# A change to a kernel

A Trainium2 kernel in Tile for eight cores. Each change is traced through the code before it is run; then its result is given, and at the end why.

## The inputs

From the reference program:

~~~python
D_MODEL = 1024
BATCH = 1
SEQ = 1024
DEPTH = 1
N_META = 16
ATTN_HEADS = 8
HEAD_DIM = D_MODEL // 16
D_ATTN = ATTN_HEADS * HEAD_DIM
CONV_GROUPS = 8
D_CONV = D_MODEL // 2
CONV_WIDTH = 3
D_MIX = D_ATTN + D_CONV
Q_BLOCK = 128
EPS = 1e-6
SPLIT_SIZES = (D_ATTN, D_ATTN, D_ATTN, ATTN_HEADS, D_ATTN, D_CONV, D_CONV, D_CONV, D_CONV)
D_IN = sum(SPLIT_SIZES)
SPLIT_POINTS = tuple(int(s) for s in np.cumsum(SPLIT_SIZES)[:-1])
kernel_name = "hymba_fox_shortconv_hybrid"
_drawn_inputs = setup_float32
def setup_float32(seed: int = 0) -> dict:
    key = jax.random.key(0)
    ks = jax.random.split(key, 10)
    f32 = jnp.float32
    x = jax.random.normal(ks[0], (BATCH, SEQ, D_MODEL), f32)
    meta = jax.random.normal(ks[1], (N_META, D_MODEL), f32)
    norm_g = 1.0 + 0.02 * jax.random.normal(ks[2], (DEPTH, D_MODEL), f32)
    w_in = jax.random.normal(ks[3], (DEPTH, D_MODEL, D_IN), f32) * D_MODEL ** -0.5
    b_f = jax.random.uniform(ks[4], (DEPTH, ATTN_HEADS), f32, minval=1.0, maxval=5.0)
    conv_w = jax.random.normal(ks[5], (DEPTH, CONV_WIDTH, D_CONV), f32) * CONV_WIDTH ** -0.5
    attn_norm_g = 1.0 + 0.02 * jax.random.normal(ks[6], (DEPTH, D_ATTN), f32)
    conv_norm_g = 1.0 + 0.02 * jax.random.normal(ks[7], (DEPTH, D_CONV), f32)
    w_out = jax.random.normal(ks[8], (DEPTH, D_MIX, D_MODEL), f32) * D_MIX ** -0.5
    final_norm_g = 1.0 + 0.02 * jax.random.normal(ks[9], (D_MODEL,), f32)
    return {"x": x, "meta": meta, "norm_g": norm_g, "w_in": w_in, "b_f": b_f,
            "conv_w": conv_w, "attn_norm_g": attn_norm_g, "conv_norm_g": conv_norm_g,
            "w_out": w_out, "final_norm_g": final_norm_g}
def setup_float32(seed=0):
    import zlib
    import numpy as np
    out = dict(_drawn_inputs(seed))
    spreads = {}
    factors = {'norm_g': 2.755, 'attn_norm_g': 7.539, 'conv_norm_g': 8.0, 'final_norm_g': 2.846}
    for name, (base, spread) in spreads.items():
        noise = np.random.default_rng([zlib.crc32(name.encode()), seed]).standard_normal(out[name].shape)
        drawn = base * np.exp(spread * noise) if base else spread * noise
        out[name] = __import__('jax').numpy.asarray(drawn.astype(out[name].dtype))
    for name, factor in factors.items():
        out[name] = (out[name] * factor).astype(out[name].dtype)
    return out
def setup_inputs():
    return {k: jnp.asarray(v).astype(jnp.bfloat16) for k, v in setup_float32(0).items()}
~~~

## The kernel

This version passes the check below.

~~~python
import numpy as np
import concourse.bass as bass
from concourse import mybir
from concourse.libnrt import PhysicalAddress, get_dma_mask_from_physical, logical_to_physical_core_id
BF = mybir.dt.bfloat16
F32 = mybir.dt.float32
ALU = mybir.AluOpType
AF = mybir.ActivationFunctionType
EPS = 1e-6
NCH = 4
CW = 256
NT = 8
def input_shard_spec():
    return {}
def _phys(arm):
    first = arm.logical - arm.logical % 8
    return [logical_to_physical_core_id(first + d, arm.node_id_4, trn_type="TRN2") for d in range(8)]
def _spread(me, phys, per):
    taken = 0
    out = [0] * 8
    order = sorted(range(8), key=lambda d: bin(get_dma_mask_from_physical(me, phys[d])).count("1"))
    for d in order:
        free = get_dma_mask_from_physical(me, phys[d]) & ~taken
        mine = [e for e in range(16) if free >> e & 1][:per]
        assert len(mine) == per
        out[d] = sum(1 << e for e in mine)
        taken |= out[d]
    return out
def _xfer(src, dst, phys, mask, sem):
    pa = PhysicalAddress.from_phys(phys)
    return bass.RemoteDMATransfer(
        dma_engine_mask=mask,
        srcs=[src],
        dsts=[bass.Dst(dst, rid=pa.rid, pnc=pa.pnc, write_sem=sem.sem)],
        alu_op=0,
    )
def kernel(tc, ins, outs):
    nc = tc.nc
    x, meta, w_in, w_out, out = ins["x"], ins["meta"], ins["w_in"], ins["w_out"], outs[0]
    nc.scalar.preload_act_table_set("natural_log_exp_and_others")
    pid = nc.sync.partition_id()
    eye = np.eye(128, dtype=np.float32)
    tri = np.triu(np.ones((128, 128), np.float32))
    far = np.triu(np.full((128, 128), 1e30, np.float32), 1)
    blk = np.zeros((128, 128), np.float32)
    blk[64:, 64:] = 1.0 / 64
    sel = (np.arange(128)[:, None] % 32 == np.arange(128)[None, :] % 32).astype(np.float32)
    eye_d = nc.inline_tensor(eye)
    consts = nc.inline_tensor(np.concatenate([tri, far, blk, sel], axis=1))
    with (
        tc.sbuf_pool(name="sb", bufs=1) as sb,
        tc.sbuf_pool(name="wk", bufs=2) as wk,
        tc.psum_pool(name="pst", bufs=2) as pst,
        tc.psum_pool(name="psp", bufs=2) as psp,
        tc.psum_pool(name="pss", bufs=2) as pss,
        tc.psum_pool(name="psm", bufs=2) as psm,
    ):
        xm = sb.tile([128, 1024], BF, name="xm")
        xc_ = [sb.tile([128, 2, 1024], BF, name=f"x{c}") for c in range(NCH)]
        W = sb.tile([128, 8, 514], BF, name="W")
        cst = sb.tile([128, 512], F32, name="cst")
        eyef = sb.tile([128, 128], F32, name="eyef")
        gn = sb.tile([128, 128], BF, name="gn")
        gcol = sb.tile([128, 8], F32, name="gcol")
        bfb = sb.tile([128, 1], BF, name="bfb")
        gv = sb.tile([128, 1], BF, name="gv")
        cw = sb.tile([128, 3], BF, name="cw")
        wo = sb.tile([128, 8, 1024], BF, name="wo")
        xr = sb.tile([128, NCH, 256], BF, name="xr")
        fg = sb.tile([128, 256], BF, name="fg")
        def ld_x(c):
            nc.sync.dma_start(out=xc_[c][:], in_=x[0, 256 * c:256 * c + 256, :].rearrange("(t p) n -> p t n", p=128))
        def ld_w(slot, base):
            nc.sync.dma_start(
                out=W[:, :, 64 * slot:64 * slot + 64],
                in_=w_in[0, :, bass.ds(pid * 64 + base, 64)].rearrange("(k p) n -> p k n", p=128),
            )
        nc.vector.memset(xm[:], 0.0)
        nc.vector.memset(gn[:], 0.0)
        nc.sync.dma_start(out=xc_[0][:, 0, :], in_=x[0, 0:128, :])
        nc.scalar.dma_start(out=xc_[0][:, 1, :], in_=x[0, 128:256, :])
        nc.scalar.dma_start(out=eyef[:], in_=eye_d[:, :])
        nc.scalar.dma_start(out=gn[0:8, :], in_=ins["norm_g"][0].rearrange("(k p) -> k p", p=128))
        nc.scalar.dma_start(out=xm[0:16, :], in_=meta[:, :])
        for slot, base in ((0, 512), (1, 2568), (2, 0), (3, 3080), (7, 1024)):
            ld_w(slot, base)
        nc.sync.dma_start(out=W[:, :, 512:513], in_=w_in[0, :, bass.ds(pid + 1536, 1)].rearrange("(k p) o -> p k o", p=128))
        nc.sync.dma_start(out=bfb[:], in_=ins["b_f"][0:1, bass.ds(pid, 1)].partition_broadcast(128).rearrange("p a o -> p (a o)"))
        nc.sync.dma_start(out=cst[:], in_=consts[:, :])
        nc.sync.dma_start(out=cw[64:128, :], in_=ins["conv_w"][0, :, bass.ds(pid * 64, 64)].rearrange("w c -> c w"))
        ld_w(6, 2056)
        ld_x(1)
        for slot, base in ((4, 1544), (5, 3592)):
            ld_w(slot, base)
        nc.sync.dma_start(out=gv[0:64, :], in_=ins["attn_norm_g"][0:1, bass.ds(pid * 64, 64)].rearrange("o c -> c o"))
        nc.sync.dma_start(out=gv[64:128, :], in_=ins["conv_norm_g"][0:1, bass.ds(pid * 64, 64)].rearrange("o c -> c o"))
        ld_x(2)
        ld_x(3)
        nc.sync.dma_start(out=wo[0:64, :, :], in_=w_out[0, 0:512, :].rearrange("(r p) n -> p r n", p=64))
        nc.sync.dma_start(out=wo[64:128, :, :], in_=w_out[0, 512:1024, :].rearrange("(r p) n -> p r n", p=64))
        for j in range(4):
            nc.sync.dma_start(
                out=xr[32 * j:32 * j + 32, :, :],
                in_=x[0, :, 256 * j:256 * j + 256].rearrange("(c r w) n -> r w c n", c=NCH, r=8)[bass.ds(pid, 1)].rearrange("o w c n -> (o w) c n"),
            )
            nc.sync.dma_start(out=fg[32 * j:32 * j + 32, :], in_=ins["final_norm_g"][256 * j:256 * j + 256].partition_broadcast(32))
        eyeb = sb.tile([128, 128], BF, name="eyeb")
        blkb = sb.tile([128, 128], BF, name="blkb")
        trib = sb.tile([128, 128], BF, name="trib")
        lfh = sb.tile([128, 9], BF, name="lfh")
        lfl = sb.tile([128, 9], BF, name="lfl")
        epsc = sb.tile([128, 1], F32, name="epsc")
        onec = sb.tile([128, 1], F32, name="onec")
        zeroc = sb.tile([128, 1], F32, name="zeroc")
        gvf = sb.tile([128, 1], F32, name="gvf")
        cwf = sb.tile([128, 3], F32, name="cwf")
        bff = sb.tile([128, 1], F32, name="bff")
        nc.vector.memset(epsc[:], EPS)
        nc.vector.memset(onec[:], 1.0)
        nc.vector.memset(zeroc[:], 0.0)
        nc.vector.tensor_copy(eyeb[:], eyef[:])
        TRI, FAR, SEL = cst[:, 0:128], cst[:, 128:256], cst[:, 384:512]
        uT = sb.tile([128, 8, 1040], BF, name="uT")
        kg = sb.tile([128, 1040], BF, name="kg")
        qz = sb.tile([128, 1024], BF, name="qz")
        pT = sb.tile([128, 1040], F32, name="pT")
        vn = sb.tile([128, 8, 64], BF, name="vn")
        vm = sb.tile([128, 64], BF, name="vm")
        lf = sb.tile([128, 9], F32, name="lf")
        cb = sb.tile([128, 1040], F32, name="cb")
        sz = sb.tile([128, 1024], BF, name="sz")
        yo2 = [sb.tile([128, 128], BF, name=f"yo{i}") for i in range(2)]
        sq2 = [sb.tile([128, CW], BF, name=f"sq{i}") for i in range(2)]
        mixs = [sb.tile([128, CW], BF, name=f"mix{c}") for c in range(NCH)]
        ma = [sb.tile([128, 8, 32], BF, name=f"ma{c}") for c in range(NCH)]
        ob = [sb.tile([128, 8, 256], BF, name=f"ob{c}") for c in range(NCH)]
        nc.gpsimd.memset(qz[:], 0.0)
        nc.gpsimd.memset(vm[:], 0.0)
        for t in yo2 + sq2:
            nc.gpsimd.memset(t[:], 0.0)
        def g_fold(eng, s0, s1):
            for k in range(8):
                e1 = 64 * s1 + (s1 == 8)
                eng.tensor_scalar(W[:, k, 64 * s0:e1], W[:, k, 64 * s0:e1], gcol[:, k:k + 1], None, ALU.mult)
        gt = psm.tile([128, 128], BF, name="gt", tag="pm")
        nc.tensor.transpose(gt[:], gn[:], eyeb[:])
        nc.vector.tensor_copy(gcol[:], gt[:, 0:8])
        def late_consts():
            nc.vector.tensor_copy(trib[:], TRI)
            nc.vector.tensor_copy(blkb[:], cst[:, 256:384])
            nc.vector.tensor_copy(gvf[:], gv[:])
            nc.vector.tensor_copy(cwf[64:128], cw[64:128])
            nc.vector.tensor_copy(bff[:], bfb[:])
        def evac_tp(dst, src, eng):
            if eng == 0:
                nc.vector.tensor_copy(dst, src)
            else:
                nc.scalar.copy(dst, src)
        def norm(srcs, sq_dve=()):
            n = len(srcs)
            ssq = wk.tile([128, 3], F32, name="ssq")
            rs = wk.tile([128, 3], F32, name="rs")
            junk = wk.tile([128, 1024], BF, name="junk")
            us = []
            for i, src in enumerate(srcs):
                if i in sq_dve:
                    junk2 = wk.tile([128, 1024], BF, name="junk2")
                    nc.vector.tensor_tensor_reduce(junk2[:], src, src, 1.0, 0.0, ALU.mult, ALU.add, ssq[:, i:i + 1])
                else:
                    nc.scalar.activation(junk[:], src, AF.Square, accum_out=ssq[:, i:i + 1])
            nc.scalar.activation(rs[:, 0:n], ssq[:, 0:n], AF.Ln, scale=1.0 / 1024, bias=epsc[:])
            nc.scalar.activation(rs[:, 0:n], rs[:, 0:n], AF.Exp, scale=-0.5)
            for i, src in enumerate(srcs):
                u = wk.tile([128, 1024], BF, name="u", bufs=5)
                nc.vector.tensor_scalar(u[:], src, rs[:, i:i + 1], None, ALU.mult)
                us.append(u)
            return us
        def transp(u, col0, ncol, eng):
            tp = pst.tile([128, 8, 128], BF, name="tp")
            for k in range(8):
                nc.tensor.transpose(tp[:, k, :], u[:, 128 * k:128 * k + 128], eyeb[:])
            evac_tp(uT[:, :, col0:col0 + ncol], tp[:, :, 0:ncol], eng)
        def project(s0, c0, n):
            ps = psp.tile([128, 272], F32, name="pj")
            for k in range(8):
                nc.tensor.matmul(ps[:, 0:n], lhsT=W[:, k, 64 * s0:64 * s0 + 128], rhs=uT[:, k, c0:c0 + n], start=k == 0, stop=k == 7)
            return ps
        H = slice(64, 128)
        st = {}
        def span(c):
            return (0, 272) if c == 0 else (16 + 256 * c, 256)
        def G1(c):
            c0, n = span(c)
            ps = project(0, c0, n)
            nc.scalar.copy(kg[:, c0:c0 + n], ps[:, 0:n])
        def G2(c):
            c0, n = span(c)
            x0 = 16 + 256 * c
            o = x0 - c0
            ps = project(2, c0, n)
            nc.scalar.activation(qz[0:64, 256 * c:256 * c + 256], ps[0:64, o:o + 256], AF.Copy, scale=-0.125)
            nc.vector.tensor_tensor(pT[H, c0:c0 + n], ps[H, 0:n], kg[H, c0:c0 + n], ALU.mult)
            t1 = wk.tile([128, CW], F32, name="t1")
            nc.vector.tensor_scalar(t1[H], pT[H, x0:x0 + 256], cwf[H, 2:3], None, ALU.mult)
            nc.vector.scalar_tensor_tensor(t1[H], pT[H, x0 - 1:x0 + 255], cwf[H, 1:2], t1[H], ALU.mult, ALU.add)
            nc.vector.scalar_tensor_tensor(t1[H], pT[H, x0 - 2:x0 + 254], cwf[H, 0:1], t1[H], ALU.mult, ALU.add)
            st["t1", c] = t1
        def V(c):
            tiles = ([-1] if c == 0 else []) + [2 * c, 2 * c + 1]
            m = len(tiles)
            ps = psp.tile([128, 272], F32, name="pj")
            for t, j in enumerate(tiles):
                c0 = 0 if j < 0 else 16 + 128 * j
                for k in range(8):
                    nc.tensor.matmul(ps[:, 65 * t:65 * t + 65], lhsT=uT[:, k, c0:c0 + 128], rhs=W[:, k, 448:513], start=k == 0, stop=k == 7)
            p3 = ps[:, 0:65 * m].rearrange("p (t n) -> p t n", n=65)
            if c == 0:
                nc.vector.tensor_copy(vm[0:16, :], ps[0:16, 0:64])
            nc.vector.tensor_copy(vn[:, 2 * c:2 * c + 2, :], p3[:, m - 2:m, 0:64])
            z = wk.tile([128, 3], F32, name="fz")
            a = wk.tile([128, 3], F32, name="fa")
            mn = wk.tile([128, 3], F32, name="fm")
            nc.vector.tensor_scalar(z[:, 0:m].unsqueeze(2), p3[:, :, 64:65], bff[:], None, ALU.add)
            nc.vector.tensor_scalar(mn[:, 0:m], z[:, 0:m], 0.0, None, ALU.min)
            nc.vector.scalar_tensor_tensor(a[:, 0:m], mn[:, 0:m], 2.0, z[:, 0:m], ALU.mult, ALU.subtract)
            nc.scalar.activation(a[:, 0:m], a[:, 0:m], AF.Exp)
            nc.scalar.activation(a[:, 0:m], a[:, 0:m], AF.Ln, bias=onec[:])
            l0 = tiles[0] + 1
            nc.vector.tensor_tensor(lf[:, l0:l0 + m], mn[:, 0:m], a[:, 0:m], ALU.subtract)
            nc.vector.tensor_copy(lfh[:, l0:l0 + m], lf[:, l0:l0 + m])
            nc.vector.tensor_tensor(lfl[:, l0:l0 + m], lf[:, l0:l0 + m], lfh[:, l0:l0 + m], ALU.subtract)
        def CS(c):
            for j in ([-1] if c == 0 else []) + [2 * c, 2 * c + 1]:
                c0, n = (0, 16) if j < 0 else (16 + 128 * j, 128)
                ps = psm.tile([128, 256], F32, name="pm", tag="pm")
                nc.tensor.matmul(ps[:, 0:n], lhsT=lfh[:, j + 1:j + 2].broadcast_to([128, 128]), rhs=trib[:, 0:n], start=True, stop=False)
                nc.tensor.matmul(ps[:, 0:n], lhsT=lfl[:, j + 1:j + 2].broadcast_to([128, 128]), rhs=trib[:, 0:n], start=False, stop=True)
                prev = zeroc[:] if j < 0 else cb[:, c0 - 1:c0]
                nc.vector.tensor_scalar(cb[:, c0:c0 + n], ps[:, 0:n], prev, None, ALU.add)
                if j >= 0:
                    cm = wk.tile([128, 128], F32, name="cm", bufs=3)
                    nc.gpsimd.tensor_tensor(cm[:], cb[:, c0:c0 + n], FAR, ALU.add)
                    st["cm", j] = cm
        def Gb(c):
            x0 = 16 + 256 * c
            y = wk.tile([128, CW], F32, name="y")
            ps = project(5, x0, 256)
            nc.vector.tensor_tensor(y[H], ps[H, 0:256], st["t1", c][H], ALU.mult)
            sq = sq2[c % 2]
            nc.gpsimd.tensor_tensor(sq[H], y[H], y[H], ALU.mult)
            st["y", c] = y
        def Gz(c):
            x0 = 16 + 256 * c
            ps = project(4, x0, 256)
            e = wk.tile([128, CW], F32, name="e")
            nc.scalar.activation(e[:], ps[:, 0:256], AF.Exp, scale=-1.0)
            nc.scalar.activation(e[:], e[:], AF.Ln, bias=onec[:])
            nc.scalar.activation(e[:], e[:], AF.Exp, scale=-1.0)
            nc.vector.scalar_tensor_tensor(sz[:, 256 * c:256 * c + 256], ps[:, 0:256], gvf[:], e[:], ALU.mult, ALU.mult)
        def BLK(c):
            y = st["y", c]
            pm = psm.tile([128, 256], F32, name="pm", tag="pm")
            nc.tensor.matmul(pm[:], lhsT=blkb[:], rhs=sq2[c % 2][:], start=True, stop=True)
            r = wk.tile([128, CW], F32, name="r")
            nc.scalar.activation(r[H], pm[H], AF.Ln, bias=epsc[H])
            nc.scalar.activation(r[H], r[H], AF.Exp, scale=-0.5)
            nc.gpsimd.tensor_tensor(y[H], y[H], r[H], ALU.mult)
            nc.gpsimd.tensor_tensor(mixs[c][H, :], y[H], sz[H, 256 * c:256 * c + 256], ALU.mult)
        def S_segs(i):
            d0 = 16 + 128 * i
            if d0 <= 384:
                return [(0, d0 + 128, True)]
            h = 384 if d0 < 800 else 464
            if d0 - h + 128 <= 512:
                return [(0, h, False), (h, d0 + 128 - h, True)]
            return [(0, h, False), (h, d0 - h, False), (d0, 128, True)]
        def S(i, part=None):
            nx = 128 * i
            d0 = 16 + nx
            segs = S_segs(i)
            if part is None or part == 0:
                st["sp", i] = wk.tile([128, 1040], F32, name="sp", bufs=3)
                st["mt", i] = wk.tile([128, 4], F32, name="mt", bufs=4)
                st["mi", i] = (3.0e38, 0)
            for a0, w, has_d in (segs if part is None else segs[part:part + 1]):
                sp, mt = st["sp", i], st["mt", i]
                mx, s = st["mi", i]
                Sp = pss.tile([128, 512], F32, name="S")
                nc.tensor.matmul(Sp[:, 0:w], lhsT=qz[:, nx:nx + 128], rhs=kg[:, a0:a0 + w], start=True, stop=True)
                wf = w - 128 if has_d else w
                if wf:
                    nc.vector.tensor_tensor_reduce(sp[:, a0:a0 + wf], Sp[:, 0:wf], cb[:, a0:a0 + wf], 1.0, mx, ALU.add, ALU.min, mt[:, s:s + 1])
                    mx, s = mt[:, s:s + 1], s + 1
                if has_d:
                    nc.vector.tensor_tensor_reduce(sp[:, d0:d0 + 128], Sp[:, wf:w], st["cm", i][:], 1.0, mx, ALU.add, ALU.min, mt[:, s:s + 1])
                    mx, s = mt[:, s:s + 1], s + 1
                    n = d0 + 128
                    P = wk.tile([128, 1040], BF, name="P", bufs=3)
                    l = wk.tile([128, 1], F32, name="l", bufs=4)
                    nc.scalar.activation(P[:, 0:n], sp[:, 0:n], AF.Exp, scale=-1.0, bias=mx, accum_out=l[:])
                    l2 = wk.tile([128, 1], F32, name="l2", bufs=4)
                    nc.vector.tensor_scalar(l2[:], l[:], l[:], EPS, ALU.mult, ALU.mult)
                    st["P", i], st["l2", i] = P, l2
                st["mi", i] = (mx, s)
        def TP(i, eng):
            P = st["P", i]
            PT = wk.tile([128, 9, 128], BF, name="PT", bufs=3)
            nb_ = i + 2
            cuts = [0, nb_] if nb_ <= 4 else [0, nb_ // 2, nb_]
            for x, (b0, b1) in enumerate(zip(cuts[:-1], cuts[1:])):
                tp = pst.tile([128, 8, 128], BF, name="tp")
                for b in range(b0, b1):
                    s0 = 0 if b == 0 else 16 + 128 * (b - 1)
                    nc.tensor.transpose(tp[:, b - b0, :], P[:, s0:s0 + 128], eyeb[:])
                evac_tp(PT[:, b0:b1, :], tp[:, 0:b1 - b0, :], (eng + x) % 2)
            st["PT", i] = PT
        def O(i):
            PT = st["PT", i]
            nb_ = i + 2
            o = psm.tile([128, 256], F32, name="O", tag="pm")
            for b in range(nb_):
                nc.tensor.matmul(o[:, 0:64], lhsT=PT[:, b, :], rhs=vm[:] if b == 0 else vn[:, b - 1, :], start=b == 0, stop=b == nb_ - 1)
            ss = wk.tile([128, 1], F32, name="ss")
            jk = wk.tile([128, 64], BF, name="jk")
            nc.scalar.activation(jk[:], o[:, 0:64], AF.Square, scale=0.125, accum_out=ss[:])
            nc.scalar.activation(ss[:], ss[:], AF.Ln, bias=st["l2", i][:])
            nc.scalar.activation(ss[:], ss[:], AF.Exp, scale=-0.5)
            nc.vector.tensor_scalar(yo2[i % 2][:, 0:64], o[:, 0:64], ss[:], None, ALU.mult)
        def TY(i):
            ty = psm.tile([128, 128], BF, name="ty", tag="pm")
            nc.tensor.transpose(ty[:], yo2[i % 2][:], eyeb[:])
            c, h = i // 2, i % 2
            nc.vector.tensor_tensor(mixs[c][0:64, 128 * h:128 * h + 128], ty[0:64, :], sz[0:64, 128 * i:128 * i + 128], ALU.mult)
        def T(c, us):
            for t in range(2):
                transp(us[t], 16 + 256 * c + 128 * t, 128, t)
        PE = mybir.EngineType.PE
        with tc.manual_schedule(engines={PE}):
            u0 = norm([xc_[0][:, 0, :], xc_[0][:, 1, :]], sq_dve=(1,))
            T(0, u0)
            um = norm([xm[:]])
            transp(um[0], 0, 16, 0)
            g_fold(nc.vector, 0, 2)
            G1(0)
            g_fold(nc.vector, 2, 4)
            g_fold(nc.vector, 7, 8)
            late_consts()
            u1 = norm([xc_[1][:, 0, :], xc_[1][:, 1, :]])
            G2(0)
            V(0)
            g_fold(nc.vector, 4, 7)
            T(1, u1)
            Gb(0)
            CS(0)
        for t in ob:
            nc.gpsimd.memset(t[:], 0.0)
        with tc.collective(replica_groups=[list(range(8))], shared_outs=[t[:] for t in ma + ob], sems=2 * NCH) as cc:
            def exchange(c):
                for arm in tc.SwitchCoreId([mybir.EngineType.Pool], n=512):
                    rank, phys = arm.logical % 8, _phys(arm)
                    me = phys[rank]
                    mk = _spread(me, phys, 2)
                    cc.remote_dma_fused([
                        _xfer(mixs[c][:, 32 * d:32 * d + 32], ma[c][:, rank, :], phys[d], mk[d], cc.sems[c])
                        for d in range(8)])
                cc.wait_inc(cc.sems[c], 16, acquire=[ma[c][:]], expected_ns=2500)
            def finish(c):
                po = psm.tile([128, 256], F32, name="po", tag="pm")
                for k in range(8):
                    for j in range(4):
                        nc.tensor.matmul(po[32 * j:32 * j + 32, :], lhsT=ma[c][:, k, :], rhs=wo[:, k, 256 * j:256 * j + 256],
                                         start=k == 0, stop=k == 7, tile_position=(0, 32 * j))
                h = wk.tile([128, 256], F32, name="h")
                jh = wk.tile([128, 256], BF, name="jh")
                sh = wk.tile([128, 1], F32, name="sh")
                og = wk.tile([128, 256], BF, name="og")
                nc.vector.tensor_tensor(h[:], po[:], xr[:, c, :], ALU.add)
                nc.scalar.activation(jh[:], h[:], AF.Square, accum_out=sh[:])
                pm = psm.tile([128, 256], F32, name="pm", tag="pm")
                nc.tensor.matmul(pm[:, 0:1], lhsT=SEL, rhs=sh[:], start=True, stop=True)
                nc.scalar.activation(sh[:], pm[:, 0:1], AF.Ln, scale=1.0 / 1024, bias=epsc[:])
                nc.scalar.activation(sh[:], sh[:], AF.Exp, scale=-0.5)
                nc.vector.scalar_tensor_tensor(og[:], h[:], sh[:], fg[:], ALU.mult, ALU.mult)
                for arm in tc.SwitchCoreId([mybir.EngineType.Pool], n=512):
                    rank, phys = arm.logical % 8, _phys(arm)
                    m = get_dma_mask_from_physical(phys[rank], phys[0])
                    cc.remote_dma_fused([_xfer(og[:], ob[c][:, rank, :], phys[0], m, cc.sems[NCH + c])])
                    if rank == 0:
                        n = sum(bin(get_dma_mask_from_physical(p, phys[0])).count("1") for p in phys)
                        cc.wait_inc(cc.sems[NCH + c], n, acquire=[ob[c][:]])
                for j in range(4):
                    nc.sync.dma_start(
                        out=out[0, 256 * c:256 * c + 256, 256 * j:256 * j + 256].rearrange("(r w) n -> w r n", r=8),
                        in_=ob[c][32 * j:32 * j + 32, :, :])
            with tc.manual_schedule(engines={PE}):
                u2 = norm([xc_[2][:, 0, :], xc_[2][:, 1, :]])
                Gz(0)
                BLK(0)
                S(0)
                S(1)
                G1(1)
                TP(0, 0)
                G2(1)
                TP(1, 1)
                O(0)
                T(2, u2)
                O(1)
                TY(0)
                V(1)
                TY(1)
                exchange(0)
                u3 = norm([xc_[3][:, 0, :], xc_[3][:, 1, :]])
                Gb(1)
                CS(1)
                Gz(1)
                BLK(1)
                S(2)
                S(3)
                G1(2)
                TP(2, 0)
                G2(2)
                TP(3, 0)
                O(2)
                T(3, u3)
                O(3)
                TY(2)
                V(2)
                TY(3)
                exchange(1)
                Gb(2)
                CS(2)
                Gz(2)
                BLK(2)
                S(4)
                S(5)
                G1(3)
                TP(4, 0)
                G2(3)
                O(4)
                TP(5, 0)
                V(3)
                TY(4)
                O(5)
                Gb(3)
                TY(5)
                exchange(2)
                CS(3)
                Gz(3)
                BLK(3)
                S(6)
                finish(0)
                S(7)
                TP(6, 0)
                finish(1)
                TP(7, 0)
                O(6)
                O(7)
                TY(6)
                TY(7)
                exchange(3)
                finish(2)
                finish(3)
~~~

## The check

Each version is built for the chip and then run in the instruction-level simulator with its race detector on. The run must end, and the outputs must be finite and agree with the reference within bounds. A version can fail by a data race, a semaphore race, a deadlock, NaN or inf, wrong values, a read of memory that it has not written, or a refusal by the build. The simulator fills memory that was never written with NaN and refuses most reads of bytes that still belong to an earlier tile. Tile gives a tile its slot at its first write; tiles of one tag take their slots in the order in which the code first writes them, while other ready work may be reordered; a deadlock over slots is found when the kernel is built.

## Change 1, to the kernel above

~~~diff
--- before.py
+++ after.py
@@ -85,12 +85,12 @@
         for slot, base in ((0, 512), (1, 2568), (2, 0), (3, 3080), (7, 1024)):
             ld_w(slot, base)
         nc.sync.dma_start(out=W[:, :, 512:513], in_=w_in[0, :, bass.ds(pid + 1536, 1)].rearrange("(k p) o -> p k o", p=128))
+        nc.sync.dma_start(out=cw[64:128, :], in_=ins["conv_w"][0, :, bass.ds(pid * 64, 64)].rearrange("w c -> c w"))
+        ld_x(1)
+        nc.sync.dma_start(out=cst[:], in_=consts[:, :])
         nc.sync.dma_start(out=bfb[:], in_=ins["b_f"][0:1, bass.ds(pid, 1)].partition_broadcast(128).rearrange("p a o -> p (a o)"))
-        nc.sync.dma_start(out=cst[:], in_=consts[:, :])
-        nc.sync.dma_start(out=cw[64:128, :], in_=ins["conv_w"][0, :, bass.ds(pid * 64, 64)].rearrange("w c -> c w"))
         ld_w(6, 2056)
-        ld_x(1)
-        for slot, base in ((4, 1544), (5, 3592)):
+        for slot, base in ((5, 3592), (4, 1544)):
             ld_w(slot, base)
         nc.sync.dma_start(out=gv[0:64, :], in_=ins["attn_norm_g"][0:1, bass.ds(pid * 64, 64)].rearrange("o c -> c o"))
         nc.sync.dma_start(out=gv[64:128, :], in_=ins["conv_norm_g"][0:1, bass.ds(pid * 64, 64)].rearrange("o c -> c o"))
@@ -142,13 +142,13 @@
             for k in range(8):
                 e1 = 64 * s1 + (s1 == 8)
                 eng.tensor_scalar(W[:, k, 64 * s0:e1], W[:, k, 64 * s0:e1], gcol[:, k:k + 1], None, ALU.mult)
-        gt = psm.tile([128, 128], BF, name="gt", tag="pm")
-        nc.tensor.transpose(gt[:], gn[:], eyeb[:])
-        nc.vector.tensor_copy(gcol[:], gt[:, 0:8])
+        def gcol_make():
+            gt = psm.tile([128, 128], BF, name="gt", tag="pm")
+            nc.tensor.transpose(gt[:], gn[:], eyeb[:])
+            nc.vector.tensor_copy(gcol[:], gt[:, 0:8])
         def late_consts():
             nc.vector.tensor_copy(trib[:], TRI)
             nc.vector.tensor_copy(blkb[:], cst[:, 256:384])
-            nc.vector.tensor_copy(gvf[:], gv[:])
             nc.vector.tensor_copy(cwf[64:128], cw[64:128])
             nc.vector.tensor_copy(bff[:], bfb[:])
         def evac_tp(dst, src, eng):
@@ -175,6 +175,18 @@
                 nc.vector.tensor_scalar(u[:], src, rs[:, i:i + 1], None, ALU.mult)
                 us.append(u)
             return us
+        def norm_fast(src):
+            pa = wk.tile([128, 2], F32, name="pa")
+            rs = wk.tile([128, 1], F32, name="rsf")
+            junk = wk.tile([128, 1024], BF, name="junk")
+            junk2 = wk.tile([128, 1024], BF, name="junk2")
+            nc.vector.tensor_tensor_reduce(junk2[:, 0:512], src[:, 512:1024], src[:, 512:1024], 1.0 / 1024, EPS, ALU.mult, ALU.add, pa[:, 1:2])
+            nc.scalar.activation(junk[:, 0:512], src[:, 0:512], AF.Square, accum_out=pa[:, 0:1])
+            nc.scalar.activation(rs[:], pa[:, 0:1], AF.Ln, scale=1.0 / 1024, bias=pa[:, 1:2])
+            nc.scalar.activation(rs[:], rs[:], AF.Exp, scale=-0.5)
+            u = wk.tile([128, 1024], BF, name="u", bufs=5)
+            nc.vector.tensor_scalar(u[:], src, rs[:], None, ALU.mult)
+            return u
         def transp(u, col0, ncol, eng):
             tp = pst.tile([128, 8, 128], BF, name="tp")
             for k in range(8):
@@ -336,22 +348,26 @@
                 transp(us[t], 16 + 256 * c + 128 * t, 128, t)
         PE = mybir.EngineType.PE
         with tc.manual_schedule(engines={PE}):
-            u0 = norm([xc_[0][:, 0, :], xc_[0][:, 1, :]], sq_dve=(1,))
+            u0 = [norm_fast(xc_[0][:, 0, :]), norm_fast(xc_[0][:, 1, :])]
             T(0, u0)
+            gcol_make()
             um = norm([xm[:]])
             transp(um[0], 0, 16, 0)
             g_fold(nc.vector, 0, 2)
             G1(0)
             g_fold(nc.vector, 2, 4)
+            late_consts()
+            G2(0)
             g_fold(nc.vector, 7, 8)
-            late_consts()
+            V(0)
             u1 = norm([xc_[1][:, 0, :], xc_[1][:, 1, :]])
-            G2(0)
-            V(0)
-            g_fold(nc.vector, 4, 7)
             T(1, u1)
+            g_fold(nc.vector, 5, 7)
             Gb(0)
             CS(0)
+            g_fold(nc.vector, 4, 5)
+            nc.vector.tensor_copy(gvf[:], gv[:])
+            Gz(0)
         for t in ob:
             nc.gpsimd.memset(t[:], 0.0)
         with tc.collective(replica_groups=[list(range(8))], shared_outs=[t[:] for t in ma + ob], sems=2 * NCH) as cc:
@@ -376,6 +392,9 @@
                 og = wk.tile([128, 256], BF, name="og")
                 nc.vector.tensor_tensor(h[:], po[:], xr[:, c, :], ALU.add)
                 nc.scalar.activation(jh[:], h[:], AF.Square, accum_out=sh[:])
+                st["fin", c] = (h, sh, og)
+            def finish2(c):
+                h, sh, og = st["fin", c]
                 pm = psm.tile([128, 256], F32, name="pm", tag="pm")
                 nc.tensor.matmul(pm[:, 0:1], lhsT=SEL, rhs=sh[:], start=True, stop=True)
                 nc.scalar.activation(sh[:], pm[:, 0:1], AF.Ln, scale=1.0 / 1024, bias=epsc[:])
@@ -393,70 +412,46 @@
                         out=out[0, 256 * c:256 * c + 256, 256 * j:256 * j + 256].rearrange("(r w) n -> w r n", r=8),
                         in_=ob[c][32 * j:32 * j + 32, :, :])
             with tc.manual_schedule(engines={PE}):
-                u2 = norm([xc_[2][:, 0, :], xc_[2][:, 1, :]])
-                Gz(0)
-                BLK(0)
                 S(0)
                 S(1)
-                G1(1)
-                TP(0, 0)
-                G2(1)
-                TP(1, 1)
-                O(0)
-                T(2, u2)
-                O(1)
-                TY(0)
-                V(1)
-                TY(1)
-                exchange(0)
-                u3 = norm([xc_[3][:, 0, :], xc_[3][:, 1, :]])
-                Gb(1)
-                CS(1)
-                Gz(1)
-                BLK(1)
-                S(2)
-                S(3)
-                G1(2)
-                TP(2, 0)
-                G2(2)
-                TP(3, 0)
-                O(2)
-                T(3, u3)
-                O(3)
-                TY(2)
-                V(2)
-                TY(3)
-                exchange(1)
-                Gb(2)
-                CS(2)
-                Gz(2)
-                BLK(2)
-                S(4)
-                S(5)
-                G1(3)
-                TP(4, 0)
-                G2(3)
-                O(4)
-                TP(5, 0)
-                V(3)
-                TY(4)
-                O(5)
-                Gb(3)
-                TY(5)
-                exchange(2)
-                CS(3)
-                Gz(3)
-                BLK(3)
-                S(6)
-                finish(0)
-                S(7)
+                BLK(0)
+                u2 = norm([xc_[2][:, 0, :], xc_[2][:, 1, :]])
+                us = {2: u2}
+                for c in range(1, NCH):
+                    a, b = 2 * c - 2, 2 * c - 1
+                    V(c)
+                    G1(c)
+                    TP(a, 0)
+                    G2(c)
+                    TP(b, 0)
+                    O(a)
+                    Gb(c)
+                    O(b)
+                    CS(c)
+                    if c + 1 < NCH:
+                        T(c + 1, us[c + 1])
+                    else:
+                        finish(0)
+                    if c + 2 < NCH:
+                        us[c + 2] = norm([xc_[c + 2][:, 0, :], xc_[c + 2][:, 1, :]])
+                    TY(a)
+                    S(a + 2)
+                    Gz(c)
+                    TY(b)
+                    exchange(c - 1)
+                    S(b + 2)
+                    BLK(c)
+                finish(1)
+                finish2(0)
                 TP(6, 0)
-                finish(1)
+                finish2(1)
                 TP(7, 0)
                 O(6)
+                finish(2)
                 O(7)
                 TY(6)
+                finish2(2)
                 TY(7)
                 exchange(3)
-                finish(2)
                 finish(3)
+                finish2(3)
~~~

### Trace

1. The hunks, in diff order.
 - Loads: `cw`, `ld_x(1)`, `cst`, `bfb` and W slots 4 and 5 change places on the sync queue.
 - `gt`/`gcol` become `gcol_make()`, using tag `pm`. `late_consts` loses the `gvf` copy.
 - New `norm_fast`: tags `pa`, `rsf`, and `junk`, `junk2`, `u`.
 - First PE block: `norm_fast` for u0, `gcol_make` after `T(0)`, folds split as 0-2, 2-4, 7-8, 5-7, 4-5, `V(0)` earlier, then the `gvf` copy and `Gz(0)`.
 - `finish` is split. `h`, `sh`, `og` pass through `st["fin", c]` to `finish2`.
 - The second PE block becomes a loop over c = 1..3 plus a tail. `finish2(2)` now precedes `exchange(3)`.

2. Loads. Every destination keeps its shape and slice. The slots are disjoint columns of W, 64 wide, with column 512 apart. Queue order does not imply completion order, but Tile draws the consumers' waits from the access history, so no reader relies on the old sequence. Closed.

3. `norm_fast` operands. `tensor_tensor_reduce(junk2[:, 0:512], src[:, 512:1024], src[:, 512:1024], 1.0 / 1024, EPS, ALU.mult, ALU.add, pa[:, 1:2])`: is EPS a seed? `S` passes 1.0 and `mx` in these positions, with `mx` starting at 3.0e38 for a min and later being the previous minimum, so the second is the seed and the first the scale. Column 1 therefore holds EPS plus the second half's sum over 1024. ACT puts the first half's sum of squares in column 0. `AF.Ln, scale=1.0 / 1024, bias=pa[:, 1:2]` gives ln(mean + EPS), since the Trainium skill's ScalarE page defines func(scale * in + bias), with a [128,1] bias pointer allowed. Exp with -0.5 gives the inverse root. The halves 0:512 and 512:1024 cover the row once. Both columns are written before the Ln and are fp32. `junk` and `junk2` are never read, so their unwritten halves do not matter.

4. Slots of `u` (5). First writes: u0 two, um one, u1 two, u2 two, u3 two. u2 takes slots freed by `T(0)`, and u3 those freed by um's transposes and `T(1)`. Each reader precedes its replacement on PE, and `us[3]` is made at c=1 while `T(3)` is issued at c=2. `pa` and `rsf` have two tiles each in two slots. Space growth is a few small tiles.

5. Folds. Does a projection read an unfolded slot, or a slot folded twice? `G1(0)` reads columns 0:128, folded by (0,2). `G2(0)` reads 128:256, folded by (2,4). `V(0)` reads 448:513, and (7,8) gives `e1 = 512 + 1 = 513`. `Gb(0)` reads `64*5` to 448, slots 5 and 6, folded by (5,7). `Gz(0)` reads 256:384, slots 4 and 5, with slot 4 folded by (4,5) just before. Each slot is folded once. `gcol_make()` precedes the first fold, and `gn` is memset then loaded before it. Closed.

6. Constants. `late_consts()` precedes `G2(0)`, which needs `cwf`, and `V(0)`, which needs `bff`; `trib` and `blkb` precede `CS(0)` and `BLK(0)`. `gvf` is read only in `Gz`, and `nc.vector.tensor_copy(gvf[:], gv[:])` stands before `Gz(0)`. The removed line loses nothing. `V(0)` also reads uT columns 0:128, written by `transp(um[0], 0, 16, 0)` and `T(0)`.

7. Loop trip c=1, a=0, b=1. S(0), S(1) and BLK(0) are before it. `V(1)`, `G1(1)`, `G2(1)` use uT columns 272:528 from `T(1)`. `TP(0)`, `TP(1)` read P0, P1. `Gb(1)` uses t1 from `G2(1)`. `CS(1)` uses lfh/lfl from `V(1)` and trib. `T(2)` uses u2. `TY(0)` reads sz chunk 0 from `Gz(0)`. `S(2)` covers kg 0:400, with kg to 528 ready. `exchange(0)` follows `TY(0)`, `TY(1)` and `BLK(0)`, which together fill both halves of `mixs[0]`. `S(3)` and `BLK(1)` follow `Gz(1)`.

8. Trip c=2: the same with a=2, b=3; uT from `T(2)`, sz chunk 1 from `Gz(1)`, `exchange(1)` after `BLK(1)`. Trip c=3: a=4, b=5, `T` is replaced by `finish(0)`, whose `ma[0]` came with `exchange(0)`. `S(6)` and `S(7)` reach kg 1040, complete after `G1(3)`. In the tail `TP(6)`, `TP(7)`, `O`, `TY` precede `exchange(3)`, and `BLK(3)` ended the last trip. No index is skipped.

9. Rotating SBUF tags. `cm` has 3: cm0, cm1, cm2, then cm3 reuses cm0's slot; S(0) already stands earlier on PE, and its DVE reader needs nothing later. At c=2 and c=3 the previous pair has likewise been consumed. `P` has 3 and at most two live; `PT` the same. `l2` has 4, and `O(i)` reads it before i+4 is written. `t1(c)` is read in `Gb(c)`; `y(c)` is read in `BLK(c)`, before `y(c+2)`. The fixed `sq2[c % 2]` is read by `BLK(c)` before `Gb(c+2)`, and `yo2` alternates O(a), O(b), TY(a), TY(b).

10. PSUM. Four pools of two one-bank tags make eight banks, unchanged. Does a held bank wait on a later PE instruction? `pm` order in a trip: O(a), O(b), CS twice, po at c=3, TY(a), TY(b), BLK. O's readers need l2 and own ACT/DVE work; CS's reader needs the previous cb; po's needs `xr`; TY's needs sz; BLK's needs epsc. The tail is po1, pm0, pm1, O6, po2, O7, TY6, pm2, TY7, po3, pm3; each evacuation depends only on earlier PE work. For `pj`, V, G1, G2, Gb, Gz readers need bff, kg, t1 and gvf, all produced earlier. No cycle.

11. The split finish. `h` and `sh` have two slots. Live spans: 0 and 1 overlap; `finish2(0)` and `finish2(1)` both come before `finish(2)`; 2 ends before `finish(3)`. So h2 waits for og0's compute, whose SEL matmul is earlier on PE. `og` is first written in `finish2`, so its order is 0,1,2,3 with og2 waiting for og0's transfer. How the collective reports that a source has been read is not printed; nothing printed ties it to `exchange(3)`.

12. Cross-core waits. `finish(2)` needs only `exchange(2)`, issued earlier by every core. Rank 0's wait in `finish2(2)` needs sends from all ranks, none of which depends on `exchange(3)`. If rank 0's Pool holds there, its own `exchange(3)` is late, but the other ranks' `finish2(2)` sends do not wait for it. Each `cc.sems` entry still serves one chunk and one purpose: c for exchange, NCH + c for the gather, with counts 16 and n unchanged. No second increment source appears.

13. Weighing. No fault follows from the printed lines. The riskiest access is `Gz(0)` with the split folds and the moved `gvf`; the (4,5) fold and the `gvf` copy directly before it close it. The next is og2 reuse and the gather before `exchange(3)`, closed by their dependence on `exchange(2)` and earlier only, apart from the unprinted source release. The forecast is a pass.

Verdict before the run: it passes the check (chance of passing: 86 in 100).

### Result

The version passed the check.

## Why change 1 passed

A near version read memory that it had not written, or went out of bounds:

~~~text
concourse.bass_interp.WorkerFailure: Worker process crashed during simulation: 1 (exit code 1), 2 (exit code 1), 3 (exit code 1), 4 (exit code 1), 5 (exit code 1), 6 (exit code 1), 7 (exit code 1), 8 (exit code 1)
Worker 1 raised RuntimeError: Attempt to read data for sbuf tensor cwf_176 (id: 31) accessed memory that's uninitialized
(The other workers' errors are in this exception's `raised`, and on stderr.)
~~~

From that version to this one:

~~~diff
--- before.py
+++ after.py
@@ -86,8 +86,8 @@
             ld_w(slot, base)
         nc.sync.dma_start(out=W[:, :, 512:513], in_=w_in[0, :, bass.ds(pid + 1536, 1)].rearrange("(k p) o -> p k o", p=128))
+        nc.sync.dma_start(out=cw[64:128, :], in_=ins["conv_w"][0, :, bass.ds(pid * 64, 64)].rearrange("w c -> c w"))
         ld_x(1)
         nc.sync.dma_start(out=cst[:], in_=consts[:, :])
         nc.sync.dma_start(out=bfb[:], in_=ins["b_f"][0:1, bass.ds(pid, 1)].partition_broadcast(128).rearrange("p a o -> p (a o)"))
-        nc.sync.dma_start(out=cw[64:128, :], in_=ins["conv_w"][0, :, bass.ds(pid * 64, 64)].rearrange("w c -> c w"))
         ld_w(6, 2056)
         for slot, base in ((5, 3592), (4, 1544)):
@@ -150,5 +150,4 @@
             nc.vector.tensor_copy(trib[:], TRI)
             nc.vector.tensor_copy(blkb[:], cst[:, 256:384])
-            nc.vector.tensor_copy(gvf[:], gv[:])
             nc.vector.tensor_copy(cwf[64:128], cw[64:128])
             nc.vector.tensor_copy(bff[:], bfb[:])
@@ -358,7 +357,7 @@
             G1(0)
             g_fold(nc.vector, 2, 4)
+            late_consts()
             G2(0)
             g_fold(nc.vector, 7, 8)
-            late_consts()
             V(0)
             u1 = norm([xc_[1][:, 0, :], xc_[1][:, 1, :]])
@@ -368,4 +367,5 @@
             CS(0)
             g_fold(nc.vector, 4, 5)
+            nc.vector.tensor_copy(gvf[:], gv[:])
             Gz(0)
         for t in ob:
~~~

The place that could most easily have broken is the convolution weight `cwf`. `G2(c)` reads `cwf[H, 2:3]`, `cwf[H, 1:2]` and `cwf[H, 0:1]`, and the only writer is `nc.vector.tensor_copy(cwf[64:128], cw[64:128])` inside `late_consts()`. Tile derives dependencies from accesses in the order the code makes them, so a read traced before its only write has no producer to wait for.

In the passing version `late_consts()` stands directly before `G2(0)`. In the near version the order was `G2(0)`, `g_fold(nc.vector, 7, 8)`, `late_consts()`, and its run crashed in all eight workers; the error printed, that of Worker 1, names `sbuf tensor cwf_176`, which "accessed memory that's uninitialized". `bff`, made by the same call, was still before `V(0)` there, which fits the message naming `cwf`.

The other constant moved is `gvf`: its copy left `late_consts` but stands before `Gz(0)`, its first reader. Each W slot is folded once before its projection, slot 4 by `g_fold(nc.vector, 4, 5)` ahead of `Gz(0)`. The earlier `conv_w` load changes only when `cw` arrives; the copy depends on it in either place. The rule comes from the message and the code's order.

On a chip. No chip run of this version is shown, and a pass in the simulator leaves that open.

The trace in hindsight. The forecast was right, and step 6 decided it: `late_consts()` precedes `G2(0)`, "which needs `cwf`". Step 10 is false in "Four pools of two one-bank tags": each of `pst`, `psp`, `pss`, `psm` has one tag (`tp`, `pj`, `S`, `pm`) with two bufs, one bank each; the total of eight is right. Step 9's "at most two live" for `P` is true: in each trip both `TP` calls come before the next two `S` calls, and P6 and P7 are the only two left for the tail. Step 11 left the release of `og`'s source open as not printed; the pass shows no fault there in the simulator. Step 12 is wrong to suppose that rank 0's Pool could hold at the wait in `finish2(2)`: by default `cc.wait_inc` only announces a count and executes nothing, so later accesses to `ob[2]` wait, and `exchange(3)` is not delayed by it.

To carry over. When a reordering moves a helper that prepares constants, check for each tile it writes that the call still stands, in code order, before the first function that reads that tile.
